# A change to a kernel

A Trainium2 kernel in raw Bass. Each change is traced through the code before it is run; then its result is given, and at the end why.

## The inputs

From the reference program:

~~~python
D_MODEL = 1024
BATCH = 1
SEQ = 512
DEPTH = 2
DEC_BATCH = 8
DEC_SEQ = 4
PAST_LEN = 4096
PAGE_SIZE = 128
D_FF = 2816
ML_HEADS = 4
ML_DK = 128
ML_DV = D_MODEL // ML_HEADS
GLA_HEADS = 4
GLA_DK = 128
GLA_DV = D_MODEL // GLA_HEADS
GLA_RANK = 16
GLA_TAU = 16.0
LRU_WIDTH = D_MODEL
LRU_BLOCKS = 8
LRU_BW = LRU_WIDTH // LRU_BLOCKS
LRU_C = 8.0
CONV_W = 4
CHUNK = 64
N_BRANCH = 3
EPS = 1e-6
ML_QK = ML_HEADS * ML_DK
GLA_QK = GLA_HEADS * GLA_DK
SPLITS = (ML_QK, ML_QK, D_MODEL, D_MODEL, 2 * ML_HEADS, GLA_QK, GLA_QK, D_MODEL, D_MODEL, GLA_RANK, LRU_WIDTH, LRU_WIDTH, N_BRANCH * D_MODEL)
D_IN = ML_QK * 2 + D_MODEL * 2 + 2 * ML_HEADS + GLA_QK * 2 + D_MODEL * 2 + GLA_RANK + LRU_WIDTH * 2 + N_BRANCH * D_MODEL
kernel_name = 'hybrid_mlstm_gla_rglru_macaron_step'
F32 = jnp.float32
~~~

The reference program's inputs, by name, type and shape:

~~~text
x_prompt: float32 [1, 512, 1024]
x_sample: float32 [8, 4, 1024]
state_mlstm_C: float32 [2, 8, 4, 256, 128]
state_mlstm_n: float32 [2, 8, 4, 128]
state_mlstm_m: float32 [2, 8, 4]
state_gla_S: float32 [2, 8, 4, 128, 256]
state_lru_h: float32 [2, 8, 1024]
state_lru_conv: float32 [2, 8, 3, 1024]
norm_ffn1: float32 [2, 1024]
w_ffn1_in: float32 [2, 1024, 5632]
w_ffn1_out: float32 [2, 2816, 1024]
norm_mix: float32 [2, 1024]
w_in: float32 [2, 1024, 11288]
b_ml_if: float32 [2, 8]
g_ml_norm: float32 [2, 1024]
w_gla_lr2: float32 [2, 16, 512]
b_gla_gate: float32 [2, 512]
g_gla_norm: float32 [2, 1024]
w_conv: float32 [2, 4, 1024]
b_conv: float32 [2, 1024]
w_lru_a: float32 [2, 8, 128, 128]
b_lru_a: float32 [2, 1024]
w_lru_i: float32 [2, 8, 128, 128]
b_lru_i: float32 [2, 1024]
lru_lambda: float32 [2, 1024]
w_out: float32 [2, 1024, 1024]
norm_ffn2: float32 [2, 1024]
w_ffn2_in: float32 [2, 1024, 5632]
w_ffn2_out: float32 [2, 2816, 1024]
norm_final: float32 [1024]
~~~

## The kernel

This version passes the check below. Parts that the changes do not touch are left out, as marked.

~~~python
from contextlib import ExitStack
import concourse.bass as bass
from concourse import mybir
F32 = mybir.dt.float32
F32R = mybir.dt.float32r
I32 = mybir.dt.int32
ALU = mybir.AluOpType
ACT = mybir.ActivationFunctionType
ds = bass.ds
P = 128
D = 1024
KT = D // P
# ... lines 13 to 19 left out
HEADS = 4
# ... lines 21 to 36 left out
FFN_TILES = 2 * sum(FF_HALVES) + 2 * KT
HEAD_BLOCKS, HEAD_TILES = 4, 8
LRU_BLOCKS, LRU_TILES = 3, 6
MIX_BLOCKS = 2 * HEADS * HEAD_BLOCKS + KT // 2 * LRU_BLOCKS
GATE_TILES = 2
MIX_TILES = GATE_TILES + 2 * HEADS * HEAD_TILES + KT // 2 * LRU_TILES
# ... lines 43 to 47 left out
TILE_MIX = FFN_TILES
TILE_OUT = TILE_MIX + MIX_TILES
TILE_FFN2 = TILE_OUT + OUT_TILES
LAYER_TILES = TILE_FFN2 + FFN_TILES
# ... lines 52 to 57 left out
STORES = 2 + HEADS * 3 + HEADS * 2 + 4
# ... lines 59 to 80 left out
def trunk(nc, x_T, w_up1, w_down1, w_mix, w_gates, w_o, w_up2, w_down2, vec, b_if, w_lr2, w_ra, w_ri, consts, level_masks,
          m0, c0, n0, s0, h0, conv0, o_y, o_pc, o_pm, o_ps, o_ph, o_pconv,
          o_sc, o_sn, o_sm, o_ss, o_sh, o_sconv, rows_dram):
    with ExitStack() as ctx:
        def sb(name, shape, dt=F32, where=ctx):
            return where.enter_context(nc.sbuf_tensor(name, shape, dt))
        def sem(name):
            return ctx.enter_context(nc.semaphore(name))
        x = sb("x", [P, KT, N])
        xh = sb("xh", [P, KT, N], F32R)
        xl = sb("xl", [P, KT, N], F32R)
        stage = sb("stage", [P, 2, W_SLOT])
        wh = sb("wh", [P, 2, W_SLOT], F32R)
        wl = sb("wl", [P, 2, W_SLOT], F32R)
        V = sb("vectors", [P, V_ALL])
        ones = sb("ones", [P, P])
        ident = sb("ident", [P, P])
        eps_t = sb("eps_t", [P, 1])
        one_t = sb("one_t", [P, 1])
        zero_t = sb("zero_t", [P, 1])
        acc = sb("acc", [P, N])
        sq = sb("sq", [P, N])
        xg = sb("xg", [P, N])
        sd = sb("sd", [P, N])
        rstd = sb("rstd", [P, N])
        sdT = sb("sdT", [P, 5])
        rstdT = sb("rstdT", [P, 5])
        c8 = sb("c8", [P, DEPTH * KT])
        nc8 = sb("nc8", [P, DEPTH * KT])
        masks = sb("masks", [P, NIN, G], I32)
        ident_g = sb("ident_g", [P, G])
        inner = sb("inner", [P, NC, G])
        neg_p = sb("neg_p", [P, P])
        neg_s = sb("neg_s", [NS, NS])
        seqm = sb("seqm", [P, SEQS])
        seq0 = sb("seq0", [P, SEQS])
        wSs = sb("wSs", [P, NS])
        xs = sb("xs", [P, KT + 1, 2 * NS], F32R)
        reset = sb("reset", [P, N])
        bif = sb("bif", [HEADS, DEPTH, 2])
        m0t = sb("m0t", [HEADS, DEPTH, SEQS])
        t8 = sb("t8", [P, SEQS])
        m_out = sb("m_out", [HEADS, 1 + SEQS])
        lxp = sb("lxp", [P, 2, T + 3])
        lxs = sb("lxs", [P, 2, SEQS, TS + 3])
        h0t = sb("h0t", [P, KT, SEQS])
        cv0 = sb("cv0", [P, KT, SEQS, 3])
        ff = ExitStack()
        hh = sb("hh", [P, FF_HALVES[0], N], F32R, ff)
        hl = sb("hl", [P, FF_HALVES[0], N], F32R, ff)
        gwh, gwl = (t[:, FF_HALVES[1]:FF_HALVES[0], :].rearrange("p t n -> p (t n)")[:, 0:GATE_W] for t in (hh, hl))
        gs = sb("gs", [P, N], where=ff)
        us = sb("us", [P, N], where=ff)
        sg = sb("sg", [P, N], where=ff)
        hp = sb("hp", [P, N], where=ff)
        gstage = sb("gstage", [P, GATE_W], where=ff)
        ff.close()
        merged = sb("merged", [P, KT, N])
        heads = ExitStack()
        qT = sb("qT", [P, N], where=heads)
        kT = sb("kT", [P, N], where=heads)
        qs = sb("qs", [P, N], where=heads)
        Qm = sb("Qm", [P, SEQS * (NS + TS)], where=heads)
        val = sb("val", [P, NC + 1, DV + 1], where=heads)
        seven = sb("seven", [P, NL, N], where=heads)
        wS = sb("wS", [P, N], where=heads)
        Kw = sb("Kw", [P, NC, P], where=heads)
        tmpv = sb("tmpv", [NS, DV], where=heads)
        Kf = sb("Kf", [P, P], where=heads)
        w1 = sb("w1", [P, 1], where=heads)
        K4 = sb("K4", [P, P], F32R, heads)
        V4 = sb("V4", [P, DV], F32R, heads)
        Kws = sb("Kws", [P, SEQS, P], F32R, heads)
        Cst = sb("Cst", [P, NC, DV + 1], where=heads)
        CS = sb("CS", [P, SEQS, DV], where=heads)
        nS = sb("nS", [P, 2, SEQS], where=heads)
        qn = sb("qn", [P, NS], where=heads)
        hsq = sb("hsq", [P, 2, N], where=heads)
        Hh = sb("Hh", [P, 2, N], where=heads)
        Gm = sb("Gm", [P, 2, N], where=heads)
        tg = sb("tg", [P, N], where=heads)
        cols = sb("cols", [P, (NC + 1) * HEADS], where=heads)
        lr2 = sb("lr2", [P, P], where=heads)
# ... lines 164 to 177 stand in the diff
        pcv = sb("pcv", [P, KT, 3], where=lru)
        scv = sb("scv", [P, KT, SEQS, 3], where=lru)
        lru.close()
        def psum(name, shape):
            return ctx.enter_context(nc.psum_tensor(name, shape, F32))
        pair = [psum("stream_a", [P, 2, 512]), psum("stream_b", [P, 2, 512])]
        Q = psum("mix", [P, 4, 512])
        const_loaded = sem("const_loaded")
        x_loaded = [sem("x_loaded_0"), sem("x_loaded_1")]
        vec_loaded = sem("vec_loaded")
        block_loaded = [sem("block_loaded_0"), sem("block_loaded_1")]
        hi_done = sem("hi_done")
        split_done = sem("split_done")
        tile_done = sem("tile_done")
        tile_free = sem("tile_free")
        silu_done = sem("silu_done")
        h_done = sem("h_done")
        sq_ready = sem("sq_ready")
        first_low = sem("first_low_parts")
        xh_ready = sem("xh_ready")
        acc_ready = sem("acc_ready")
        norm_sum = sem("norm_sum")
        sd_ready = sem("sd_ready")
        c8_in = sem("c8_in")
        gate_loaded = sem("gate_loaded")
        gate_hi = sem("gate_hi")
        gate_split = sem("gate_split")
        gate_in = sem("gate_in")
        gate_ln = sem("gate_ln")
        rows_ready = sem("rows_ready")
        rows_stored = sem("rows_stored")
        root_done = sem("root_done")
        head_samples = sem("head_samples")
        heads_done = sem("heads_done")
        state_stored = sem("state_stored")
        gate_act = sem("gate_act")
        dve_chain, act_chain = sem("dve_chain"), sem("act_chain")
        init_done = sem("init_done")
        a_rows = sem("a_rows_loaded")
        a_cs = sem("a_state_loaded")
        a_si, a_exin, a_ex = sem("a_si"), sem("a_exp_in"), sem("a_exp")
        a_scores, a_kw, a_u, a_c = sem("a_scores"), sem("a_weights"), sem("a_update"), sem("a_state")
        a_den, a_out, a_h, a_us = sem("a_denominator"), sem("a_out"), sem("a_h"), sem("a_sample_update")
        a_mean, a_hc, a_sq, a_sqs = sem("a_mean"), sem("a_centred"), sem("a_squares"), sem("a_square_sum")
        a_var = sem("a_var")
        a_rd, a_rows_read, b_rd, b_rows_read = (sem("a_state_read"), sem("a_state_rows"), sem("b_state_read"),
                                                sem("b_state_rows"))
        a_row, a_keys, b_keys = sem("a_exponent_row"), sem("a_sample_keys"), sem("b_sample_keys")
        b_outs = sem("b_sample_out")
        xs_ready = sem("xs_ready")
        b_lr, b_cs = sem("b_lr_loaded"), sem("b_state_loaded")
        b_z, b_zin, b_ln, b_diff, b_exp = sem("b_z"), sem("b_z_in"), sem("b_ln"), sem("b_diff"), sem("b_exp")
        b_fac, b_ring, b_took = sem("b_factors"), sem("b_ring_full"), sem("b_ring_took")
        b_u, b_c, b_out, b_h = sem("b_update"), sem("b_state"), sem("b_out"), sem("b_h")
        b_us, b_sq, b_sqs, b_var = sem("b_sample_update"), sem("b_squares"), sem("b_square_sum"), sem("b_var")
        l_vec, l_w = sem("l_vectors_loaded"), sem("l_weights_loaded")
        l_xc, l_ri, l_sig, l_at, l_min, l_mult = (sem("l_conv"), sem("l_gates"), sem("l_sigmoids"), sem("l_decay"),
                                                  sem("l_mult_in"), sem("l_mult"))
        l_act = sem("l_act")
        m_ready = sem("m_ready")
        lru_done = sem("lru_done")
        y_ready = sem("y_ready")
        y_stored = sem("y_stored")
        RB, SI, EM, Ex = seven[:, 0:4, :], seven[:, 4, :], seven[:, 5, :], seven[:, 6, :]
        glr = xg[64:80, :]
        kh, bc, eb = sq, acc, sd
        rr, aa = sd, (sq, xg)
        first_sq = [merged[:, m, :] for m in range(KT)]
        raw = sq
        Qm_own = Qm.rearrange("p (s t) -> p s t", s=SEQS)[:, :, 0:TS]
        def halves(ap):
            return ap.rearrange("p (a b) -> p a b", a=2)
        def banks(p):
            return p[:, :, 0:HALF]
        block = ctx.enter_context(nc.Block())
        @block.sync
        def _(sp):
            sp.dma_start(V[:], vec).then_inc(vec_loaded, 16)
            def load(n, slot, src):
                sp.wait_ge(split_done, n + 1)
# ... lines 258 to 294 left out
            sp.wait_ge(state_stored, 16 * DEPTH * STORES)
# ... lines 296 to 330 left out
        def _(pe):
# ... lines 332 to 379 left out
            def ffn(L, first, first_tile, h_base, norm):
                n = L * LAYER_BLOCKS + first
                t = L * LAYER_TILES + first_tile
# ... lines 383 to 427 left out
            def gate_block(L):
                pe.wait_ge(const_loaded, 16 * CONST_LOADS)
                pe.wait_ge(gate_split, L + 1)
                tile(L * LAYER_TILES + (TILE_MIX + 1), 1, KT, P, 0, weights=(gwh, gwl), count=GATE_TILES,
# ... lines 432 to 459 left out
            def mlstm_head(L, i, first=False):
                B = L * HEADS + i
                n = L * LAYER_BLOCKS + i * HEAD_BLOCKS + BLK_MIX
                t = L * LAYER_TILES + i * HEAD_TILES + (TILE_MIX + GATE_TILES)
# ... lines 464 to 470 left out
                pe.wait_ge(root_done, L * (2 * HEADS) + i + 1)
# ... lines 472 to 545 left out
            def gla_head(L, i, first=False, last=False):
                B = L * HEADS + i
                n = L * LAYER_BLOCKS + i * HEAD_BLOCKS + (BLK_MIX + HEADS * HEAD_BLOCKS)
                t = L * LAYER_TILES + i * HEAD_TILES + (TILE_MIX + GATE_TILES + HEADS * HEAD_TILES)
                if first:
                    pe.wait_ge(root_done, L * (2 * HEADS) + HEADS + 1 + i)
# ... lines 552 to 556 left out
                def scores():
                    pe.wait_ge(b_fac, B + 1)
                    pe.wait_ge(root_done, L * (2 * HEADS) + HEADS + 1 + i)
# ... lines 560 to 574 left out
                        if r == 3:
                            mm.then_inc(b_ring, 1)
                    pe.transpose(Q[0:NS, 2, 2 * P:3 * P], kh[:, sm], ident[:])
                    pe.matmul(Q[0:NS, 2, 3 * P:3 * P + NS], kT[:, sm], qT[:, sm], start=True, stop=True)
                    for e in range(NLS):
                        lv = seven[:, NL - NLS + e, sm]
                        mm = pe.matmul(Q[0:NS, 2, 3 * P + (e + 1) * NS:3 * P + (e + 2) * NS], lv, lv, start=True, stop=True)
                    mm.then_inc(b_ring, 1)
                    for c in range(NC):
                        sl = slice(c * C, (c + 1) * C)
                        mm = pe.transpose(Q[:, 3, sl], kh[:, sl], ident[:])
                    mm.then_inc(b_ring, 1)
                pair_block(n + 2, t + 4, 0, scores)
                pe.wait_ge(b_took, B + 1)
                for c in range(NC):
                    pe.matmul(Q[:, c, 0:DV], Kw[:, c, :], val[:, c, 0:DV], start=True, stop=True).then_inc(b_u, 1)
                def chunk_outputs(v):
                    vs = slice(v * P, (v + 1) * P)
                    for c in range(NC):
                        sl = slice(c * C, (c + 1) * C)
                        mm = pe.matmul(Q[:, v, sl], val[:, c, vs], wS[:, sl], start=True, stop=c == 0)
                        if c:
                            mm = pe.matmul(Q[:, v, sl], Cst[:, c - 1, vs], qs[:, sl], start=False, stop=True)
                    return mm
                def outputs():
                    pe.wait_ge(b_c, B * NC + NC)
                    if not last:
                        decays(B + 1, 2)
                    chunk_outputs(0)
                    pe.wait_ge(b_cs, B * 16 + 16)
                    if not last:
                        pe.wait_ge(b_zin, B + 2)
                    state_reads(3, b_rd)
                    chunk_outputs(1).then_inc(b_out, 1)
                    pe.wait_ge(b_rows_read, B + 1)
                    for v in range(2):
                        pe.matmul(Q[:, 2, v * NS:(v + 1) * NS], val[:, NC, v * P:(v + 1) * P], wSs[:],
                                  start=True, stop=False, skip_group_check=True)
                        mm = sample_states(2, v, v * NS)
                    mm.then_inc(b_outs, 1)
                    pe.wait_ge(b_keys, B + 1)
                    sample_updates(0, 3, b_us)
                taken = L * (8 * HEADS) + i * 4 + (4 * HEADS + 1)
                def second():
                    pe.wait_ge(b_h, B + 1)
                    sample_updates(1, 2, b_us)
                def third():
                    pe.wait_ge(b_sqs, B + 1)
                    column_sum(hsq[:, 0], 0, b_var)
                    pe.wait_ge(head_samples, taken + 1)
                    sample_updates(2, 3, b_us)
                pair_block(n + 3, t + 6, 1, outputs, ((), ((4, second), (6, third))))
                pe.wait_ge(head_samples, taken + 2)
                sample_updates(3, 2, b_us)
            def lru_pair(L, i, j2):
                pr = L * (KT // 2) + i * 2 + j2
                n = L * LAYER_BLOCKS + i * 6 + (BLK_MIX + 2 * HEADS * HEAD_BLOCKS + 3 * j2)
                t = L * LAYER_TILES + i * 12 + (TILE_MIX + GATE_TILES + 2 * HEADS * HEAD_TILES + 6 * j2)
                def gates(j):
                    if j2 == 0 and j == 0:
                        pe.wait_ge(l_w, L * 64 + i * 32 + 32)
                    pe.wait_ge(l_xc, pr * 2 + (j + 1))
                    pe.wait_ge(l_sig, pr * 2 + (j + 1))
                    for w_, b_ in ((wra, 0), (wri, 2)):
                        for h in range(2):
                            mm = pe.matmul(Q[:, b_ + h, 0:HALF], w_[:, 2 * j2 + j, :], xc[:, j, h * HALF:(h + 1) * HALF],
                                           start=True, stop=True)
                    mm.then_inc(l_ri, 1)
                s0_ = j2 % 2
                pair_block(n, t, s0_)
                pair_block(n + 1, t + 2, 1 - s0_, lambda: gates(0))
                gates(1)
                pair_block(n + 2, t + 4, s0_)
            for L in range(DEPTH):
                ffn(L, 0, 0, 0, L * (3 * KT) + KT)
                gate_block(L)
                mlstm_head(L, 0, first=True)
                with pe.Fori(1, HEADS) as i:
                    mlstm_head(L, i)
                gla_head(L, 0, first=True)
                with pe.Fori(1, HEADS - 1) as i:
                    gla_head(L, i)
                gla_head(L, HEADS - 1, last=True)
                with pe.Fori(0, KT // 4) as i:
                    lru_pair(L, i, 0)
                    lru_pair(L, i, 1)
                with pe.Fori(0, OUT_BLOCKS // 2) as i:
                    for j in range(2):
                        n = L * LAYER_BLOCKS + i * 2 + (BLK_OUT + j)
                        t = L * LAYER_TILES + i * 4 + (TILE_OUT + 2 * j)
                        block_ready(n)
                        for ks in (range(KT - 2), range(KT - 2, KT)) if j == 0 else (range(KT),):
                            for e in range(2):
                                tile(t + e, e, KT, 2 * P, e * P, act=(mh, ml), weights=(wh[:, j], wl[:, j]), ks=ks,
                                     late=lambda left: pe.wait_ge(m_ready, L * KT + (KT - left)))
                ffn(L, BLK_FFN2, TILE_FFN2, sum(FF_HALVES), L * (3 * KT) + 3 * KT)
            pe.wait_ge(acc_ready, DEPTH * 3 * KT + KT)
            norm_squares().then_inc(norm_sum, 1)
        @block.scalar
        def _(act):
            chain = Chain(act, act_chain, init_done)
            act.wait_ge(init_done, 1)
            act.dma_start(stage[:, 0, :], w_up1[0, 0]).then_inc(block_loaded[0], 16)
            for h in range(2):
                part = slice(h * (KT // 2), (h + 1) * (KT // 2))
                act.dma_start(x[:, part, :], x_T[:, part, :]).then_inc(x_loaded[h], 16)
            def ln_1p_exp_neg_abs(dst, src, done):
                chain.link(act.activation(dst, src, ACT.Abs))
                chain.link(act.activation(dst, dst, ACT.Exp, scale=-1.0))
                act.activation(dst, dst, ACT.Ln, bias=one_t[0:dst.shape[0], :]).then_inc(done, 1)
            def split_hi(nh, slot, through, width):
                act.wait_ge(block_loaded[slot], nh * 16 + 16)
                act.wait_ge(tile_done, through + 3)
                act.activation(wh[:, slot, 0:width], stage[:, slot, 0:width], ACT.Copy).then_inc(hi_done, 1)
            def high_part(m, g_col):
                act.activation(xh[:, m, :], x[:, m, :], ACT.Copy, scale=V[:, ds(g_col, 1)]).then_inc(xh_ready, 1)
            act.wait_ge(vec_loaded, 16)
            def first_high(slot):
                act.wait_ge(block_loaded[slot], 16)
                act.activation(wh[:, slot, :], stage[:, slot, :], ACT.Copy).then_inc(hi_done, 1)
            def first_squares(ms):
                for m in ms:
                    act.activation(first_sq[m], x[:, m, :], ACT.Square).then_inc(sq_ready, 1)
            first_high(0)
            for h in range(2):
                act.wait_ge(x_loaded[h], 16)
                for m in range(h * (KT // 2), (h + 1) * (KT // 2)):
                    high_part(m, V_FIRST + m)
                first_squares(range(2) if h == 0 else range(2, KT))
            first_high(1)
            def decay_rates():
                for l in range(DEPTH):
                    ln_1p_exp_neg_abs(c8[:, l * KT:(l + 1) * KT],
                                      V[:, l * V_COLS + V_LAM:l * V_COLS + V_LAM + KT], c8_in)
            def norm_root(k, tokens_too=False):
                act.wait_ge(norm_sum, k + 1)
                if tokens_too:
                    act.activation(sdT[:], Q[:, 2, 0:NC + 1], ACT.Sqrt, bias=eps_t[:], scale=1.0 / D)
                act.activation(halves(sd[:]), banks(Q[:, 0:2]), ACT.Sqrt, bias=eps_t[:],
                               scale=1.0 / D).then_inc(sd_ready, 1)
            def tile_taken(t):
                act.wait_ge(tile_free, t + 3)
            def squares(t, m, g_col, parts=True):
                tile_taken(t)
                if parts:
                    high_part(m, g_col)
                act.activation(sq[:], x[:, m, :], ACT.Square).then_inc(sq_ready, 1)
            def ffn(L, first, first_tile, norm, g_col, gates=False, last=False):
                nh = L * (LAYER_BLOCKS // 2) + first // 2
                t = L * LAYER_TILES + first_tile
                norm_root(norm)
                for half, tiles in enumerate(FF_HALVES):
                    def up(i, width):
                        for j in range(2):
                            tj = i * 4 + (t + 2 * j)
                            tile_taken(tj)
                            act.activation(sg[:], gs[:], ACT.Silu).then_inc(silu_done, 1)
                            split_hi(i + (nh + 1), j, tj + 1, width)
                    with act.Fori(0, tiles // 2 - 1) as i:
                        up(i, 2 * D)
                    up(tiles // 2 - 1, tiles * P)
                    if half == 0 and gates and L == 0:
                        decay_rates()
                    t, nh = t + 2 * tiles, nh + tiles // 2
                    if gates and half == 1:
                        act.wait_ge(gate_loaded, L * 16 + 16)
# ... lines 741 to 752 left out
            def gate_tiles(t, first_kind=ACT.Sigmoid):
                for v in range(2):
                    if v:
                        yield
                    tile_taken(t + v)
                    act.activation(Gm[:, v, :], tg[:], first_kind).then_inc(gate_act, 1)
                for v in range(2):
                    yield
                    tile_taken(t + 2 + v)
                    act.activation(tg[:], tg[:], ACT.Sigmoid).then_inc(gate_act, 1)
            def head_root():
                act.activation(halves(hsq[:, 1, :]), banks(Q[:, 0:2]), ACT.Sqrt, bias=eps_t[:],
                               scale=1.0 / DV).then_inc(root_done, 1)
# ... lines 766 to 768 left out
            def mlstm_head(L, i, first=False, last=False):
                B = L * HEADS + i
                nh = L * (LAYER_BLOCKS // 2) + i * (HEAD_BLOCKS // 2) + BLK_MIX // 2
                t = L * LAYER_TILES + i * HEAD_TILES + (TILE_MIX + GATE_TILES)
                stored = L * (16 * STORES) + i * 48 + 32
# ... lines 774 to 776 left out
                act.wait_ge(state_stored, stored)
# ... lines 778 to 794 left out
                act.dma_start(o_pc[L, i], Cst[:, NC - 1, 0:DV + 1]).then_inc(state_stored, 16)
                act.wait_ge(a_rd, B + 1)
                act.activation(hsq[:, 0, 0:DV], Q[:, 3, 0:DV], ACT.Copy).then_inc(a_rows_read, 1)
                next(gates)
                split_hi(nh + 2, 0, t + 5, 2 * D)
                next(gates)
                act.wait_ge(a_hc, B + 1)
                act.activation(hsq[:], Hh[:], ACT.Square).then_inc(a_sq, 1)
                act.wait_ge(a_var, B + 1)
                head_root()
                next(gates, None)
                split_hi(nh + 2, 1, t + 7, 2 * D)
                act.wait_ge(head_samples, L * (8 * HEADS) + i * 4 + 5)
                act.dma_start(o_sc[L, i], CS[:]).then_inc(state_stored, 16)
                act.dma_start(o_sn[L, i], nS[:, 1, :]).then_inc(state_stored, 16)
            def log_decays(L, i):
                B = L * HEADS + i
                act.wait_ge(b_zin, B + 1)
                if i + 1 < HEADS:
                    act.dma_start(lr2[64:80, :], w_lr2[L, i + 1]).then_inc(b_lr, 16)
                chain.restart()
                ln_1p_exp_neg_abs(seven[:, 1, :], seven[:, 0, :], b_ln)
            def gla_head(L, i):
                B = L * HEADS + i
                nh = L * (LAYER_BLOCKS // 2) + i * (HEAD_BLOCKS // 2) + (BLK_MIX + HEADS * HEAD_BLOCKS) // 2
                t = L * LAYER_TILES + i * HEAD_TILES + (TILE_MIX + GATE_TILES + HEADS * HEAD_TILES)
                stored = L * (16 * STORES) + i * 32 + (32 + 48 * HEADS)
                if i == 0:
                    log_decays(L, i)
                split_hi(nh + 1, 0, t + 1, 2 * D)
                act.wait_ge(b_diff, B + 1)
                inv = 1.0 / 16.0
                act.activation(seven[:, 0:NL - NLS, 0:T], seven[:, 0:NL - NLS, 0:T], ACT.Exp, scale=inv)
                act.activation(seven[:, NL - NLS:NL, :], seven[:, NL - NLS:NL, :], ACT.Exp, scale=inv)
                act.activation(eb[:], bc[:], ACT.Exp, scale=inv)
                act.activation(kh[:], kh[:], ACT.Exp, scale=inv).then_inc(b_exp, 1)
                act.wait_ge(state_stored, stored)
                act.dma_start(CS[:], s0[L, i]).then_inc(b_cs, 16)
                split_hi(nh + 1, 1, t + 3, 2 * D)
                gates = gate_tiles(t + 4, ACT.Silu)
                next(gates)
                next(gates)
                split_hi(nh + 2, 0, t + 5, 2 * D)
                act.wait_ge(b_c, B * NC + NC)
                act.dma_start(o_ps[L, i], Cst[:, NC - 1, 0:DV]).then_inc(state_stored, 16)
                act.wait_ge(b_rd, B + 1)
                act.activation(hsq[:, 0, 0:DV], Q[:, 3, 0:DV], ACT.Copy).then_inc(b_rows_read, 1)
                next(gates)
                act.wait_ge(b_h, B + 1)
                act.activation(hsq[:], Hh[:], ACT.Square).then_inc(b_sq, 1)
                if i + 1 < HEADS:
                    log_decays(L, i + 1)
                next(gates, None)
                split_hi(nh + 2, 1, t + 7, 2 * D)
                act.wait_ge(b_var, B + 1)
                head_root()
                act.wait_ge(head_samples, L * (8 * HEADS) + i * 4 + (4 * HEADS + 5))
                act.dma_start(o_ss[L, i], CS[:]).then_inc(state_stored, 16)
            def lru_pair(L, i, j2):
                pr = L * (KT // 2) + i * 2 + j2
                nh = L * (LAYER_BLOCKS // 2) + i * LRU_BLOCKS + (BLK_MIX + 2 * HEADS * HEAD_BLOCKS) // 2
                t = L * LAYER_TILES + i * 12 + (TILE_MIX + GATE_TILES + 2 * HEADS * HEAD_TILES + 6 * j2)
                def branch(v):
                    tile_taken(t + 4 + v)
                    act.activation(br[:, v], br[:, v], ACT.Sigmoid).then_inc(l_act, 1)
                def gates(j):
                    k = pr * 2 + j
                    g = L * V_COLS + i * 4 + (2 * j2 + j)
                    act.wait_ge(l_ri, k + 1)
                    if i * 2 + j2:
                        act.wait_ge(m_ready, k - 1)
                    act.activation(halves(rr[:]), banks(Q[:, 0:2]), ACT.Sigmoid, bias=V[:, ds(g + V_BA, 1)])
                    act.activation(halves(ii[:, j]), banks(Q[:, 2:4]), ACT.Sigmoid,
                                   bias=V[:, ds(g + V_BI, 1)]).then_inc(l_sig, 1)
                    act.wait_ge(l_sig, k + 2)
                    c = L * KT + i * 4 + (2 * j2 + j)
                    act.activation(aa[j][:], rr[:], ACT.Exp, scale=c8[:, ds(c, 1)])
                    act.activation(tt[:, j], rr[:], ACT.Tanh, scale=nc8[:, ds(c, 1)]).then_inc(l_at, 1)
                    act.wait_ge(l_min, k + 1)
                    act.activation(tt[:, j], tt[:, j], ACT.Sqrt).then_inc(l_mult, 1)
                def gelu(v):
                    tile_taken(t + 2 + v)
                    act.activation(lyg[:, v, :], lyg[:, v, :], ACT.Gelu_apprx_tanh).then_inc(l_act, 1)
# ... lines 878 to 883 stand in the diff
                gates(1)
                gelu(1)
                branch(0)
                branch(1)
                split(4)
            def mix(L):
                norm_root(L * 3 + 1, tokens_too=True)
                chain.restart()
                act.wait_ge(gate_in, L + 1)
                ln_1p_exp_neg_abs(merged[0:HEADS, 6, :], merged[0:HEADS, 5, :], gate_ln)
                split_hi(L * (LAYER_BLOCKS // 2) + BLK_MIX // 2 + 1, 0, L * LAYER_TILES + (TILE_MIX + GATE_TILES + 1), 2 * D)
                act.wait_ge(rows_ready, L + 1)
                act.dma_start(rows_dram, merged[0:HEADS, 0:4, :].rearrange("h a b -> h (a b)")).then_inc(rows_stored, 16)
                act.dma_start(o_pm[L], m_out[:, 0:1]).then_inc(state_stored, 16)
                act.dma_start(o_sm[L], m_out[:, 1:]).then_inc(state_stored, 16)
                act.wait_ge(rows_stored, L * 16 + 16)
                act.dma_start(lr2[64:80, :], w_lr2[L, 0]).then_inc(b_lr, 16)
                load_rows(0)
                mlstm_head(L, 0, first=True)
                with act.Fori(1, HEADS - 1) as i:
                    mlstm_head(L, i)
                mlstm_head(L, HEADS - 1, last=True)
                for i in range(HEADS):
                    if i == HEADS - 1:
# ... lines 908 to 915 stand in the diff
                    lru_pair(L, i, 0)
                    lru_pair(L, i, 1)
                act.wait_ge(lru_done, L + 2)
                for dst, src in ((o_ph[L], ph), (o_sh[L], sh), (o_pconv[L], pcv), (o_sconv[L], scv)):
                    act.dma_start(dst, src[:]).then_inc(state_stored, 16)
                with act.Fori(0, OUT_BLOCKS // 2) as i:
                    for j in range(2):
                        t = L * LAYER_TILES + i * 4 + (TILE_OUT + 2 * j)
                        for e in range(2):
                            squares(t + e, i * 4 + 2 * j + e, L * V_COLS + i * 4 + (V_FFN2 + 2 * j + e))
                        split_hi(L * (LAYER_BLOCKS // 2) + i + (BLK_OUT // 2 + 1), j, t + 1, 2 * D)
            for L in range(DEPTH):
                ffn(L, 0, 0, L * 3, L * V_COLS + V_MIX, gates=True)
                mix(L)
                ffn(L, BLK_FFN2, TILE_FFN2, L * 3 + 2, L * V_COLS + V_NEXT, last=L == DEPTH - 1)
            chain.end()
            act.activation(sdT[:], sdT[:], ACT.Sqrt)
            norm_root(3 * DEPTH)
        @block.vector
        def _(dve):
            chain = Chain(dve, dve_chain, init_done)
            link = chain.link
            tt_, ts_, stt = dve.tensor_tensor, dve.tensor_scalar, dve.scalar_tensor_tensor
            rs2 = halves(rstd[:])
            def tile_ready(t):
                dve.wait_ge(tile_done, t + 3)
            def take(t, slot, dst, scale=None):
                tile_ready(t)
                if scale is None:
                    ins = tt_(halves(dst), banks(pair[slot]), rs2, ALU.mult)
                else:
                    ins = stt(halves(dst), banks(pair[slot]), scale, rs2, ALU.mult, ALU.mult)
                ins.then_inc(tile_free, 1)
                dve.wait_ge(tile_free, t + 3)
            def split_lo(n, slot, width):
                dve.wait_ge(hi_done, n + 1)
                tt_(wl[:, slot, 0:width], stage[:, slot, 0:width], wh[:, slot, 0:width].bitcast(F32),
                    ALU.subtract).then_inc(split_done, 1)
            def low_part(m, g_col, n_sq, done=None):
                dve.wait_ge(xh_ready, n_sq + 1)
                ins = stt(xl[:, m, :], x[:, m, :], V[:, ds(g_col, 1)], xh[:, m, :].bitcast(F32), ALU.mult, ALU.subtract)
                if done:
                    ins.then_inc(done, 1)
            def prepare(m, g_col, n_sq, parts=True):
                if parts:
                    low_part(m, g_col, n_sq)
                dve.wait_ge(sq_ready, n_sq + 1)
                tt_(acc[:], acc[:], sq[:], ALU.add).then_inc(acc_ready, 1)
                dve.wait_ge(acc_ready, n_sq + 1)
            def residual(t, slot, m, scale):
                tile_ready(t)
                stt(halves(x[:, m, :]), banks(pair[slot]), scale, halves(x[:, m, :]),
                    ALU.mult, ALU.add).then_inc(tile_free, 1)
                dve.wait_ge(tile_free, t + 3)
            def clear_acc():
                chain.restart()
                link(dve.memset(acc[:], 0.0))
            def reciprocal_norm(k):
                dve.wait_ge(sd_ready, k + 1)
                chain.restart()
                link(dve.reciprocal(rstd[:], sd[:]))
            def ffn(L, first, first_tile, h_base, norm, g_col, gates=False, last=False):
                n = L * LAYER_BLOCKS + first
                t = L * LAYER_TILES + first_tile
                hd = L * (2 * sum(FF_HALVES)) + h_base
                reciprocal_norm(norm)
                for half, tiles in enumerate(FF_HALVES):
                    def up(i, width):
                        chain.restart()
                        for j in range(2):
                            tj = i * 4 + (t + 2 * j)
                            take(tj, 0, gs[:])
                            take(tj + 1, 1, us[:])
                            dve.wait_ge(silu_done, hd + i * 2 + (j + 1))
                            link(tt_(hp[:], sg[:], us[:], ALU.mult))
                            hi = hh[:, i * 2 + j, :]
                            link(dve.tensor_copy(hi, hp[:]))
                            tt_(hl[:, i * 2 + j, :], hp[:], hi.bitcast(F32), ALU.subtract).then_inc(h_done, 1)
                            dve.wait_ge(h_done, hd + i * 2 + (j + 1))
                            split_lo(i * 2 + (n + 2 + j), j, width)
# ... lines 996 to 1020 left out
            dve.memset(t8[:], 0.0).then_inc(root_done, 1)
            dve.wait_ge(root_done, 1)
# ... lines 1023 to 1054 left out
            def gate_rows(L):
# ... lines 1056 to 1059 left out
                take(L * LAYER_TILES + (TILE_MIX + GATE_TILES), 0, qT[:])
# ... lines 1061 to 1084 left out
                take(L * LAYER_TILES + (TILE_MIX + GATE_TILES + 1), 1, kT[:], DK ** -0.5)
# ... lines 1086 to 1147 left out
            def invert_root(number):
                dve.wait_ge(root_done, number + 2)
# ... lines 1150 to 1162 left out
            def mlstm_head(L, i, first=False):
# ... lines 1164 to 1166 left out
                t = L * LAYER_TILES + i * HEAD_TILES + (TILE_MIX + GATE_TILES)
# ... lines 1168 to 1251 left out
            def gla_head(L, i, first=False, last=False):
# ... lines 1253 to 1255 left out
                t = L * LAYER_TILES + i * HEAD_TILES + (TILE_MIX + GATE_TILES + HEADS * HEAD_TILES)
# ... lines 1257 to 1357 left out
            def lru_x(L, i, j2, j):
                t = L * LAYER_TILES + i * 12 + (TILE_MIX + GATE_TILES + 2 * HEADS * HEAD_TILES + 6 * j2)
# ... lines 1360 to 1366 left out
            def lru_pair(L, i, j2, before):
                pr = L * (KT // 2) + i * 2 + j2
                n = L * LAYER_BLOCKS + i * (2 * LRU_BLOCKS) + (BLK_MIX + 2 * HEADS * HEAD_BLOCKS + LRU_BLOCKS * j2)
                t = L * LAYER_TILES + i * 12 + (TILE_MIX + GATE_TILES + 2 * HEADS * HEAD_TILES + 6 * j2)
                chain.restart()
                def at(j):
                    return i * 4 + (2 * j2 + j)
                def take_x(j):
                    if j:
                        lru_x(L, i, j2, j)
                    dve.wait_ge(l_vec, L * 32 + 32)
                    link(dve.tensor_copy(lxs[:, j, :, 0:3], cv0[:, at(j), :, :]))
                def conv(j):
                    col = L * V_COLS + i * 4 + (2 * j2 + j)
# ... lines 1381 to 1413 left out
                def split(b):
                    split_lo(n + b, (3 * j2 + b) % 2, 2 * D)
# ... lines 1416 to 1423 left out
                last = i * 2 + j2 == KT // 2 - 1
# ... lines 1425 to 1443 left out
                else:
                    lru_x(L, i + j2, 1 - j2, 0)
                split(4)
                return merge
            def mix(L):
                dve.memset(t8[:], 0.0).then_inc(tile_free, 1)
                dve.wait_ge(tile_free, L * LAYER_TILES + (TILE_MIX + 3))
                tile_ready(L * LAYER_TILES + (TILE_MIX + 1))
                dve.tensor_copy(halves(raw[0:80]), banks(pair[1])[0:80]).then_inc(tile_free, 1)
                dve.wait_ge(tile_free, L * LAYER_TILES + (TILE_MIX + 4))
# ... lines 1454 to 1475 left out
                def merge_last_head(v):
                    if v == 0:
                        invert_root(L * (2 * HEADS) + (2 * HEADS - 1))
                        merge_head(HEADS - 1, False, heads_done)
                        dve.wait_ge(heads_done, L + 1)
                merge = merge_last_head
                for i in range(KT // 4):
                    for j2 in range(2):
                        merge = lru_pair(L, i, j2, merge)
# ... lines 1485 to 1487 left out
                with dve.Fori(0, OUT_BLOCKS // 2) as i:
                    chain.restart()
                    for j in range(2):
                        for e in range(2):
                            m = i * 4 + (2 * j + e)
                            residual(L * LAYER_TILES + TILE_OUT + m, e, m, 1.0)
                            prepare(m, L * V_COLS + V_FFN2 + m, L * (3 * KT) + 2 * KT + m)
                        split_lo(L * LAYER_BLOCKS + i * 2 + (BLK_OUT + 2 + j), j, 2 * D)
                dve.wait_ge(state_stored, L * (16 * STORES) + 16 * STORES)
# ... lines 1497 to 1611 left out
~~~

## The check

Each version is built for the chip and then run in the instruction-level simulator with its race detector on. The run must end, and the outputs must be finite and agree with the reference within bounds. A version can fail by a data race, a semaphore race, a deadlock, NaN or inf, wrong values, a read of memory that it has not written, or a refusal by the build. The simulator fills memory that was never written with NaN and refuses most reads of bytes that still belong to an earlier tile. The race detector takes semaphore waits and drains, with what follows from them, as order. Queue order serves between TensorE's matmuls and transposes, except in the row-tile case below; on another engine it does not order a compute instruction's write after an earlier compute instruction's read, whatever the distance. It also counts as data races, when nothing orders them, two engines on one PSUM bank and 32-partition quadrant, reads included; two matmuls from different row tiles of one tiling mode into one bank and quadrant; and two Pool instructions in which different Q7 cores both read or both write the same 16 partitions, the cores being counted from each operand's start partition. A wait on an engine's compute instruction covers its earlier compute instructions. Most reads of SBUF or PSUM bytes last written under another tensor's name are refused, padding included.

## Change 1, to the kernel above

~~~diff
--- before.py
+++ after.py
@@ -164,14 +164,14 @@
         heads.close()
         lru = ExitStack()
         xc = sb("xc", [P, 2, N], where=lru)
+        wra = sb("wra", [P, KT // 2, P], where=lru)
+        wri = sb("wri", [P, KT // 2, P], where=lru)
         mh = sb("mh", [P, KT, N], F32R, lru)
         ml = sb("ml", [P, KT, N], F32R, lru)
         ii = sb("ii", [P, 2, N], where=lru)
         tt = sb("tt", [P, 2, N], where=lru)
         hseq = sb("hseq", [P, 2, N], where=lru)
         lyg = sb("lyg", [P, 2, N], where=lru)
-        wra = sb("wra", [P, KT // 2, P], where=lru)
-        wri = sb("wri", [P, KT // 2, P], where=lru)
         br = sb("br", [P, 2, N], where=lru)
         ph = sb("ph", [P, KT], where=lru)
         sh = sb("sh", [P, KT, SEQS], where=lru)
@@ -878,6 +878,9 @@
                 def split(b):
                     split_hi(nh + (3 * j2 + b) // 2, (3 * j2 + b) % 2, t + 2 * b - 3, 2 * D)
                 split(2)
+                if i == 0 and j2 == 0:
+                    act.wait_ge(heads_done, L + 1)
+                    act.wait_ge(state_stored, L * (16 * STORES) + 16 * (STORES - 4))
                 gates(0)
                 gelu(0)
                 split(3)
@@ -908,8 +911,7 @@
                         act.dma_start(h0t[:], h0[L]).then_inc(l_vec, 16)
                         act.dma_start(cv0[:], conv0[L]).then_inc(l_vec, 16)
                     gla_head(L, i)
-                act.wait_ge(heads_done, L + 1)
-                act.wait_ge(state_stored, L * (16 * STORES) + 16 * (STORES - 4))
+                tile_taken(L * LAYER_TILES + (TILE_MIX + GATE_TILES + 2 * HEADS * HEAD_TILES))
                 for i in range(KT // 4):
                     act.dma_start(wra[:], w_ra[L, i]).then_inc(l_w, 16)
                     act.dma_start(wri[:], w_ri[L, i]).then_inc(l_w, 16)
~~~

### Trace

1. The diff, hunk by hunk.
- Hunk 1: `wra`, `wri` move from behind `lyg` to directly behind `xc` in the `lru` stack. They get new SBUF addresses, and `mh` to `lyg` move up by their size.
- Hunk 2: the waits on `heads_done` and `state_stored` are added in ScalarE's `lru_pair`, after `split(2)`, for `i == 0 and j2 == 0`.
- Hunk 3: those two waits leave `mix`. `tile_taken` on the first LRU tile (a `tile_free` wait) now precedes the `wra`/`wri` DMAs (`l_w`).

2. Layout. `merged` is allocated before both stacks, so `heads` and `lru` start at one offset. Slices such as `sl` over `NC` chunks, `sdT` [P, 5] and `Q[:, 2, 0:NC + 1]` give NC = 4; N is taken as 512 + 32 = 544, so a row is 2176 B. With NS = 32, TS = 4:
- `qT` 0–2176, `kT` 2176–4352, `qs` 4352–6528, `Qm` 8·36·4 = 1152 B at 6528–7680, `val` 5·257·4 = 5140 B at 7680–12820.
- `xc` 0–4352, `wra` 4·128·4 = 2048 B at 4352–6400, `wri` 6400–8448.
So `wra` lies on `qs`; `wri` lies on the end of `qs`, all of `Qm` and the start of `val`. The total is a permutation, and space does not grow.

3. Does the new wait cover TensorE's reads of `qs`, `Qm`, `val`? 2·HEADS·HEAD_TILES = 64, so the wait is `tile_free >= t + 3` with t the first LRU tile, the same t as in `lru_x(L, 0, 0, 0)`. `take` does `tile_ready(t)` (`tile_done >= t + 3`) and then increments `tile_free`. TensorE produces tile t in `pair_block(n, t, s0_)`, after the last `gla_head`, including `chunk_outputs` (reads `val`, `qs`), `sample_states` and `sample_updates(3, 2, b_us)`. The Trainium skill, "PSUM — Partial Sum Buffer", states that matmuls start and complete in program order. The chain TensorE → `tile_done` → VectorE → `tile_free` → ScalarE closes these reads, for L = 0 and L = 1 alike.

4. VectorE's own accesses to those bytes. Its writes of `qs`, `Qm`, `val` feed those matmuls and precede the take of tile t in its stream; a wait on an engine's compute instruction covers its earlier compute instructions. After the take comes `merge_last_head`. The body of `merge_head` is left out. The head stores read `Cst`, `CS` and `nS`, far above 8448. No printed ScalarE line touches `qs`, `Qm` or `val`.

5. Is `Qm` written once and kept? Its zeroing is left out. It was aliased before as well, by `mh` (old range 4352–21760), so each layer already had to rewrite it under its name. Ahead of layer 1's heads, `wri` now writes there by DMA, completed before TensorE's `l_w` wait, which precedes those heads by many waits.

6. Deadlock? ScalarE reaches `tile_taken(t)` after its last `gla_head`. Tile t needs its block split, which `split_hi(nh + 2, j, …)` inside that head has issued. VectorE's `take_x` calls `lru_x` only `if j`, so tile t is taken earlier than `lru_pair`. `split(2)` waits `tile_done >= t + 4`, meaning tile t + 1, the second of the same `pair_block`, whose slot was freed within the head. `heads_done` needs `root_done`, incremented by `head_root()` before. The `o_ss` store is issued before the moved `state_stored` wait. No cycle forms.

7. What did the removed waits guard? The weight DMAs (step 3), `split(2)`, and the later LRU writes. `split(2)` writes `wh` under its own `block_loaded` and `tile_done` waits. `gates(0)` and all later ScalarE work still follow both waits.

8. The `state_stored` value. STORES = 2 + 12 + 8 + 4 = 26; the wait is 352 for L = 0 and 768 for L = 1, all 22 stores issued so far. The last four are issued after `lru_done`, so no other increments can meet it.

9. Did VectorE inherit the stores' completion? Formerly TensorE's `l_w` wait carried it, and VectorE learned it through `hi_done` of `split(2)` and later tiles. Tile t + 2, which `gates(0)` follows, does not imply it, so VectorE's takes into `lyg` are the question. Offsets, with seven rows in `seven`: `seven` 12820–28052, `wS` to 30228, `Kw` to 32276, `tmpv` to 33300, `Kf` to 33812, `w1`, `K4` to about 34330, `V4` to 35350, `Kws` to 39450, `Cst` to 43560, `CS` to 51750, `hsq` from about 51950, `Hh` 56300, `Gm` 60650–65000. New `lru`: `mh` 8448–25856, `ml` to 43264, `ii` to 47616, `tt` to 51968, `hseq` to 56320, `lyg` 56320–60672, `br` to 65024. `lyg` falls on `Hh`, not on `CS` or `Cst`. `ii` is written by the activation that raises `l_sig`, and `tt`, `ml` and `hseq` downstream of it; all of this follows the moved waits. `Hh` is read by ScalarE's Square (covered by `b_sq` → `b_var`) and by VectorE's merge; where `before(0)` stands relative to the `lyg` take is left out.

10. Weighing. The printed lines show no certain fault. The riskiest new access is the `wri` DMA onto `Qm` and `val`, closed by `tile_taken` on the first LRU tile. The open point is VectorE's `lyg` write over `Hh`, decided by lines left out. A pass is forecast.

Verdict before the run: it passes the check (chance of passing: 66 in 100).

### Result

The version failed with a data race.

~~~text
PsumBankConflict: PSUM bank conflict (core 0): PE WRITE(mix) and the earlier Activation READ(mix) both use PSUM bank 4, partitions 0-31, and nothing orders them: the earlier instruction is Activation instruction #298 and engine PE is only synchronized with Activation instructions through #297.
Prior Instruction I-12901 : ACT Activation wait:S[b_var]>=4 out=[dt.float32@hsq_set+544:[[1088, 128], [1, 544]]] in=[dt.float32@mix_set:[[2048, 128], [512, 2], [1, 272]], dt.float32@eps_t_set:[[1, 128], [1, 1]], 0.00390625, 0] func=ActivationFunctionType.Sqrt  update:S[root_done]++1
Current Instruction I-4771 :  PE Matmult wait:S[l_sigmoids]>=R[PE_tmp_4767] out=[dt.float32@mix_set:[[2048, 128], [1, 272]]] in=[dt.float32@xc_set:[[1088, 128], [1, 272]], dt.float32@wra_set:[[512, 128], [1, 128]]] start_tensor_calc=True stop_tensor_calc=True tile_size=(128, 128) tile_position=(0, 0) 
~~~

## Trying a fix

The message sets TensorE's first gate matmul of the first LRU pair, which writes `Q[:, 0, 0:HALF]` (bank 4) from `wra` and `xc`, against Activation #298. That one is `head_root()` of the last `gla_head`: it waits `b_var` >= 4, reads `Q[:, 0:2]`, writes `hsq[:, 1]` and increments `root_done`. Before the change ScalarE waited for `heads_done` ahead of the `wra` DMA. VectorE raises `heads_done` only after `invert_root`, which waits for `root_done`, so TensorE's `l_w` wait covered that read. Hunk 3 replaced it by `tile_taken`, and the first LRU tile is taken without needing #298. The DMA follows #298 only in queue order, hence "through #297". TensorE must learn of the last root. Of `root_done`, one increment is initial and eight come per layer, so the count is L * 8 + 9, the one `invert_root` waits for. A wait in TensorE's `gates` guards the bank and leaves the early DMAs alone.

~~~diff
--- before.py
+++ after.py
@@ -634,4 +634,5 @@
                     if j2 == 0 and j == 0:
                         pe.wait_ge(l_w, L * 64 + i * 32 + 32)
+                        pe.wait_ge(root_done, L * (2 * HEADS) + (2 * HEADS + 1))
                     pe.wait_ge(l_xc, pr * 2 + (j + 1))
                     pe.wait_ge(l_sig, pr * 2 + (j + 1))
~~~

TensorE now waits for the completion of #298 before any gate matmul. The root needs only `b_var`, issued inside the last head, so no cycle forms, and the next `root_done` increment belongs to a later layer and follows the counted ones on ScalarE. Banks 6 and 7 stay covered by ScalarE's `head_samples` wait ahead of the DMAs. The risk left is VectorE's take into `lyg` over `Hh`, set by left-out lines; a pass is more likely. Chance of passing: 76 in 100.

The patched version passed the check.

The pass confirms that TensorE lacked the last root's completion. The patch cures the fault with one wait, though the patched version was not run on a chip. The early `wra`/`wri` DMAs and all three hunks stay; TensorE's first gate matmuls can no longer run ahead of the last root. At `i` = 1 the wait is already met. That `head_samples` covers banks 6 and 7 rests on VectorE lines left out.

## Why change 1 failed

The Trainium skill, "PSUM — Partial Sum Buffer", gives the rule that decides: two engines on one bank and quadrant need a semaphore between them, reads included. Before the change, the chain through `heads_done`, the weight DMAs and `l_w` supplied it.

By that page an overlap on a chip raises `PSUM_COLLISION` and mostly gives the reader wrong data; whether these two overlap in time was not tested.

The trace in hindsight. Step 7 went wrong: "`gates(0)` and all later ScalarE work still follow both waits." That sentence is true of ScalarE's `gates(0)`, but the step's list of what the removed waits guarded is incomplete. TensorE's function of the same name writes `Q` first, and no step visited it as a PSUM writer.

Step 9 saw that "TensorE's `l_w` wait carried" an inherited order, but followed it only into SBUF. Step 6 noted "`heads_done` needs `root_done`" and used it only against deadlock. Joining these two facts with the printed `banks(Q[:, 0:2])` in `head_root` and `Q[:, b_ + h, 0:HALF]` in `gates` exposes the lost edge. The place of `l_xc` against `invert_root` is left out, so the printed code made the race likely rather than certain.

Step 10 ranked only SBUF accesses as risks, and its forecast of a pass was wrong. The counts 352 and 768 recount correctly, and so do the offsets, on the sizes that the trace assumes and without padding. The open point, `lyg` over `Hh`, keeps its layout in the patched version and did not fail there.

To carry over. When a wait is moved from in front of a DMA issue, list every engine that waits on that DMA's semaphore and check each of its next writes, PSUM banks included, against the last reads that the moved wait covered.
